# A change to a kernel

A Trainium2 kernel in Tile. Each change is traced through the code before it is run; then its result is given, and at the end why.

## The inputs

From the reference program:

~~~python
D_MODEL = 1024
BATCH = 1
SEQ = 512
DEPTH = 2
D_MIX = D_MODEL
CHUNK = 128
A_GROUPS = 4
A_WIDTH = D_MIX // 4
A_HEAD = A_WIDTH // A_GROUPS
B_GROUPS = 4
B_WIDTH = D_MIX // 4
CONV_W = 3
C_HEADS = 4
C_WIDTH = D_MIX // 2
C_HEAD = C_WIDTH // C_HEADS
ROPE_BASE = 10000.0
D_PROJ = 2 * A_WIDTH + 3 * B_WIDTH + 4 * C_WIDTH
D_FF = 2816
MACARON = 0.5
EPS = 1e-6
N_EVEN = (DEPTH + 1) // 2
N_ODD = DEPTH // 2
POOL_DIM = D_MODEL // 2
POOL_WINDOWS = (2, 4, 8, 16)
N_POOL_GROUPS = len(POOL_WINDOWS)
POOL_GROUP_DIM = POOL_DIM // N_POOL_GROUPS
MLA_HEADS = 8
QK_NOPE_DIM = 64
QK_ROPE_DIM = 32
QK_DIM = QK_NOPE_DIM + QK_ROPE_DIM
V_HEAD_DIM = 64
Q_LORA_RANK = 256
KV_LORA_RANK = 128
Q_BLOCK = 128
EVEN_IN_DIM = POOL_DIM + Q_LORA_RANK + KV_LORA_RANK + QK_ROPE_DIM
EVEN_MIX_DIM = POOL_DIM + MLA_HEADS * V_HEAD_DIM
LRU_WIDTH = D_MODEL
LRU_HEADS = 4
LRU_HEAD_DIM = LRU_WIDTH // LRU_HEADS
CONV_WIDTH = 4
LRU_C = 8.0
MEM_TOKENS = 256
MEM_HEADS = 4
RMS_EPS = 1e-6
def setup_inputs(seed=0):
    out = dict(first_inputs(seed))
    for name, value in second_inputs(seed + 1).items():
        if name != "x":
            out[name + "_2"] = value
    return out
def setup_inputs(seed=0):
    import zlib
    import numpy as np
    out = dict(_drawn_inputs(seed))
    spreads = {}
    factors = {'ev_norm_2': 4.138,
     'ev_pool_scale_2': 4.693,
     'ev_q_norm_2': 8.0,
     'ev_kv_norm_2': 8.0,
     'od_norm_2': 4.72,
     'od_b_rgate_2': 8.0,
     'od_b_igate_2': 8.0,
     'xa_norm_x_2': 8.0,
     'xa_norm_mem_2': 8.0,
     'ffn_norm_2': 3.138,
     'final_norm_2': 2.792}
    for name, (base, spread) in spreads.items():
        noise = np.random.default_rng([zlib.crc32(name.encode()), seed]).standard_normal(out[name].shape)
        drawn = base * np.exp(spread * noise) if base else spread * noise
        out[name] = __import__('jax').numpy.asarray(drawn.astype(out[name].dtype))
    for name, factor in factors.items():
        out[name] = (out[name] * factor).astype(out[name].dtype)
    return out
~~~

## The kernel

This version passes the check below. Parts that the changes do not touch are left out, as marked.

~~~python
import math
from contextlib import ExitStack
import numpy as np
import concourse.bass as bass
import concourse.tile as tile
from concourse import mybir
from concourse._compat import with_exitstack
F32 = mybir.dt.float32
F32R = mybir.dt.float32r
BF16 = mybir.dt.bfloat16
I32 = mybir.dt.int32
AF = mybir.ActivationFunctionType
ALU = mybir.AluOpType
AX = mybir.AxisListType
P = 128
S = 512
D = 1024
KC = D // P
NF = 22
PARTS = (range(0, 8), range(8, 15), range(15, 22))
M = 256
EPS = 1e-6
WINDOWS = (2, 4, 8, 16)
PAD = 16
_COLS = {}
_NCOL = 0
def _add_col(name, n):
    global _NCOL
    _COLS[name] = _NCOL
    _NCOL += n
for _l in range(2):
    for _n in ("ffn1", "mix", "ffn2"):
        _add_col(f"{_n}{_l}", 8)
    _add_col(f"vn{_l}", 2)
    _add_col(f"conv{_l}", 6)
    _add_col(f"gn{_l}", 4)
    _add_col(f"xax{_l}", 8)
    _add_col(f"xam{_l}", 8)
    _add_col(f"ffn{_l}", 8)
for _n, _k in (
    ("final", 8), ("ev", 8), ("ps", 4), ("qn", 2), ("kvn", 1), ("od", 8), ("oconv", 32),
    ("ocb", 8), ("obr", 8), ("obi", 8), ("lam", 8), ("final2", 8),
):
    _add_col(_n, _k)
@with_exitstack
def kernel_body(ctx: ExitStack, tc: tile.TileContext, A, out):
    nc = tc.nc
    V, SC, T, G = nc.vector, nc.scalar, nc.tensor, nc.gpsimd
    MUL, ADD, SUB, MAX, MIN = ALU.mult, ALU.add, ALU.subtract, ALU.max, ALU.min
    cp = ctx.enter_context(tc.tile_pool(name="cp", bufs=1))
    wp = ctx.enter_context(tc.tile_pool(name="wp", bufs=1))
    pp = ctx.enter_context(tc.tile_pool(name="pp", bufs=1))
    sp = ctx.enter_context(tc.tile_pool(name="sp", bufs=2))
    ps_p = ctx.enter_context(tc.tile_pool(name="ps_p", bufs=8, space=bass.MemoryType.PSUM))
    uid = [0]
    lab = ['i']
    def nm(s):
        uid[0] += 1
        return f"{s}_{lab[0]}_{uid[0]}"
    def page(tag, dt=F32, n=S):
        return pp.tile([P, n], dt, tag=tag, name=nm(tag))
    def scr(i, n=S):
        return sp.tile([P, n], F32, tag=f"s{i}", name=nm(f"s{i}"))
    def small(tag, n, bufs=2):
        return sp.tile([P, n], F32, tag=tag, name=nm(tag), bufs=bufs)
    def psum(n=S):
        return ps_p.tile([P, n], F32, tag="ps", name=nm("ps"))
    def const(name, n, dt=F32):
        t = cp.tile([P, n], dt, tag=name, name=name)
        nc.sync.dma_start(t, A[name])
        return t
    x = [cp.tile([P, S], F32, tag=f"x{k}", name=f"x{k}") for k in range(KC)]
    nc.sync.dma_start(x[0], A["x"][:, 0, :])
    cols = const("cols", _NCOL)
    ones = cp.tile([P, P], F32, tag="ones", name="ones")
    G.memset(ones, 1.0)
    late = {}
    def col(name, i=0):
        j = _COLS[name] + i
        return cols[:, j:j + 1]
    def load_late():
        for n, k in (("c_ident", P), ("c_rope", 3), ("c_corr", 4 * PAD)):
            late[n] = const(n, k)
        neg = scr(0, P)
        nc.sync.dma_start(neg, A["c_neg"])
        for n, src in (("ident16", late["c_ident"]), ("neg16", neg)):
            late[n] = cp.tile([P, P], BF16, tag=n, name=n)
            V.tensor_copy(late[n], src)
    def tt(o, a, b, op):
        V.tensor_tensor(o, a, b, op=op)
    def weight(src, n):
        raw = wp.tile([P, 1024], F32, tag="wr", name=nm("wr"), bufs=3)
        nc.sync.dma_start(raw[:, :n], src)
        hi = wp.tile([P, 1024], F32R, tag="wh", name=nm("wh"), bufs=5)
        lo = wp.tile([P, 1024], F32R, tag="wl", name=nm("wl"), bufs=5)
        SC.activation(hi[:, :n], raw[:, :n], AF.Copy)
        tt(lo[:, :n], raw[:, :n], hi[:, :n].bitcast(F32), SUB)
        return hi, lo
    def split(hi, lo, src):
        SC.activation(hi, src, AF.Copy)
        tt(lo, src, hi.bitcast(F32), SUB)
    def split_scaled(hi, lo, src, g):
        SC.activation(hi, src, AF.Identity, scale=g)
        V.scalar_tensor_tensor(lo, src, g, hi.bitcast(F32), op0=MUL, op1=SUB)
    def mm3(ps, a, b, start, stop):
        T.matmul(ps, lhsT=a[0], rhs=b[0], start=start, stop=False)
        T.matmul(ps, lhsT=a[0], rhs=b[1], start=False, stop=False)
        T.matmul(ps, lhsT=a[1], rhs=b[0], start=False, stop=stop)
    def mm(ps, a, b, start=True, stop=True):
        T.matmul(ps, lhsT=a, rhs=b, start=start, stop=stop)
    def chunk(w, k, n=P, base=0):
        return w[0][:, base + k * n:base + (k + 1) * n], w[1][:, base + k * n:base + (k + 1) * n]
    early = []
    def project(srcs, rhs, kcs, n=S):
        ws = [early.pop(0) if early else weight(s, len(kcs) * P) for s in srcs]
        pss = [psum(n) for _ in srcs]
        for i, k in enumerate(kcs):
            for w, ps in zip(ws, pss):
                mm3(ps, chunk(w, k), rhs[k], i == 0, i == len(kcs) - 1)
        return pss
    def project_rows(src2, lhs, toks):
        pss = [psum(256) for _ in toks]
        for half in range(2):
            w = weight(src2[half], 1024)
            for t, ps in zip(toks, pss):
                for k4 in range(4):
                    k = half * 4 + k4
                    a = (lhs[k][0][:, t * P:(t + 1) * P], lhs[k][1][:, t * P:(t + 1) * P])
                    mm3(ps, a, chunk(w, k4, 256), k == 0, k == KC - 1)
        return pss
    def project_steps(src, rhs, kcs, step, done):
        w, ps = weight(src, len(kcs) * P), psum()
        for i, k in enumerate(kcs):
            mm3(ps, chunk(w, k), rhs[k], i == 0, i == len(kcs) - 1)
            if i == len(kcs) - 1:
                done(ps)
            elif i % step == step - 1:
                yield
    class Pipe:
        def __init__(self):
            self.live = []
        def round(self, unit=None):
            self.live = [u for u in self.live if next(u, self) is not self]
            if unit is not None and next(unit, self) is not self:
                self.live.append(unit)
        def flush(self):
            while self.live:
                self.round()
    def rsqrt_of(o, v, t0, t1, y0):
        SC.activation(y0, v, AF.Abs_reciprocal_sqrt)
        V.scalar_tensor_tensor(t0, v, -0.5, y0, op0=MUL, op1=MUL)
        tt(t1, t0, y0, MUL)
        V.scalar_tensor_tensor(o, t1, 1.5, y0, op0=ADD, op1=MUL)
    class Norm:
        def __init__(self, dim, n=S):
            self.dim, self.n, self.acc = dim, n, None
        def add(self, src):
            if self.acc is None:
                self.acc = sp.tile([P, self.n], F32, tag="acc", name=nm("acc"), bufs=1)
                SC.activation(self.acc, src, AF.Square)
            else:
                sq = scr(0, self.n)
                SC.activation(sq, src, AF.Square)
                if self.pool:
                    G.tensor_tensor(self.acc, sq, self.acc, op=ADD)
                else:
                    tt(self.acc, self.acc, sq, ADD)
        done = None
        pool = False
        def get(self):
            if self.done is None:
                self.done = self.finish()
            return self.done
        def finish(self, o=None):
            n = self.n
            ps = psum(n)
            mm(ps, ones, self.acc)
            v, y0, t0, t1 = scr(0, n), scr(1, n), scr(2, n), scr(3, n)
            V.tensor_scalar(v, ps, 1.0 / self.dim, EPS, op0=MUL, op1=ADD)
            if o is None:
                o = sp.tile([P, S], F32, tag="rstd", name=nm("rstd"), bufs=2)[:, :n]
            rsqrt_of(o, v, t0, t1, y0)
            return o
    def to_cols(r, n, tag="rcol"):
        ps = psum(n)
        for j in range(n):
            mm(ps[:, j:j + 1], r[:, j * P:(j + 1) * P], late["c_ident"][:, 0:1])
        o = small(tag, n)
        V.tensor_copy(o, ps)
        return o
    def xg_tile(k, part, dt=F32R, n=S):
        return pp.tile([P, n], dt, tag=f"X{k}{part}", name=nm("xg"))
    def a_tile(k):
        return (pp.tile([P, S], F32R, tag=f"A{k}h", name=nm("ah")),
                pp.tile([P, S], F32R, tag=f"A{k}l", name=nm("al")))
    class State:
        xg = None
        norm = None
    st = State()
    def norm_chunk(k, gname, pool=False):
        if k == 0:
            st.norm = Norm(D)
            st.norm.pool = pool
            st.xg = [None] * KC
        if gname is not None:
            st.xg[k] = (xg_tile(k, "h"), xg_tile(k, "l"))
            split_scaled(st.xg[k][0], st.xg[k][1], x[k], col(gname, k))
        st.norm.add(x[k])
    def x_update(m, ps, coef, gname):
        V.scalar_tensor_tensor(x[m], ps, coef, x[m], op0=MUL, op1=ADD)
        norm_chunk(m, gname)
    def pair_steps(srcs, ys, kcs):
        ws, pss = [weight(s, KC * P) for s in srcs], [psum() for _ in srcs]
        for i, k in enumerate(kcs):
            for w, ps in zip(ws, pss):
                mm3(ps, chunk(w, k), ys[k], i == 0, i == len(kcs) - 1)
            yield pss
    def project_out(src, ys, kcs, gname, first=None, hook=None):
        lab[0] = lab[0] + "O"
        first = first or pair_steps(src[:2], ys, kcs)
        for pss in first:
            pass
        for m, ps in enumerate(pss):
            x_update(m, ps, 1.0, gname)
        for m in range(2, KC):
            if m == KC - 1 and hook is not None:
                hook()
            ps, = project([src[m]], ys, kcs)
            x_update(m, ps, 1.0, gname)
        return st.norm
    def final_norm(gname, r, k):
        V.scalar_tensor_tensor(x[k], x[k], col(gname, k), r.get(), op0=MUL, op1=MUL)
    def phase(n):
        lab[0] = n
    def ffn(rstd, w_gate, w_up, w_down, coef, gname, hook=None):
        base = lab[0]
        for pi, part in enumerate(PARTS):
            lab[0] = base + f"gu{pi}"
            if pi == 1 and hook is not None:
                hook()
            ys = []
            for i, f in enumerate(part):
                pg, pu = project([w_gate[f], w_up[f]], st.xg, range(KC))
                r = rstd.get()
                gs, sl, us, a = scr(0), scr(1), scr(2), scr(3)
                tt(gs, pg, r, MUL)
                SC.activation(sl, gs, AF.Silu)
                tt(us, pu, r, MUL)
                tt(a, us, sl, MUL)
                y = a_tile(i)
                split(y[0], y[1], a)
                ys.append(y)
            n = len(part)
            lab[0] = base + f"dn{pi}"
            for m in range(KC):
                ps, = project([w_down[m][:, part[0] * P:(part[-1] + 1) * P]], ys, range(n))
                if pi < len(PARTS) - 1:
                    V.scalar_tensor_tensor(x[m], ps, coef, x[m], op0=MUL, op1=ADD)
                else:
                    x_update(m, ps, coef, gname)
        return st.norm
    def first_mixer(l, rstd):
        w = A["w_in"][l]
        wv = A["w_in_v"][l]
        ys = [None] * KC
        vtok = [page(f"P{12 + j}") for j in range(4)]
        pss = project_rows(wv[1], st.xg, range(4))
        rstd = rstd.get()
        first_qk = project([w[10], w[14]], st.xg, range(KC))
        rcol = to_cols(rstd, 4)
        crs, srs = page("P0"), page("P1")
        for name, t in (("c_cos", crs), ("c_sin", srs)):
            c = scr(0)
            nc.sync.dma_start(c, A[name])
            tt(t, c, rstd, MUL)
        def values(half, pss):
            for j in range(4):
                SC.activation(vtok[j][:, half * 256:(half + 1) * 256], pss[j], AF.Identity,
                              scale=rcol[:, j:j + 1])
        values(0, pss)
        def rotated(ps, tag):
            a, b, o = scr(0), scr(1), page(tag)
            tt(a, ps, crs, MUL)
            tt(b[0:64], ps[64:128], srs[64:128], MUL)
            tt(b[64:128], ps[0:64], srs[0:64], MUL)
            tt(o, a, b, ADD)
            return o
        def retention(h):
            e = h % 2
            dec = page(f"P{16 + e}")
            nc.sync.dma_start(dec, A["c_dec"][h])
            pq, pk = first_qk if h == 0 else project([w[10 + h], w[14 + h]], st.xg, range(KC))
            qT = rotated(pq, f"P{2 + 2 * e}")
            kT = rotated(pk, f"P{3 + 2 * e}")
            pg, = project([w[22 + h]], st.xg, range(KC))
            gs, sg = scr(0), page(f"P{6 + e}")
            tt(gs, pg, rstd, MUL)
            SC.activation(sg, gs, AF.Silu)
            yield
            b0, b1 = page("B0", n=1024), page("B1", n=1024)
            sc = [b0[:, 0:512], b0[:, 512:896], b1[:, 0:256], b1[:, 512:640]]
            for j in range(4):
                n = S - j * P
                ps = psum(n)
                mm(ps, kT[:, j * P:(j + 1) * P], qT[:, j * P:])
                tt(sc[j], ps, dec[:, :n], MUL)
# ... lines 307 to 329 left out
        def gate_values():
# ... lines 331 to 347 left out
            wsr = pp.tile([P, S], F32, tag="A0h", name=nm("wsr"))
            ws, bb = (sp.tile([P, S], F32, tag="zq", name=nm("ws"), bufs=2) for _ in range(2))
# ... lines 350 to 404 left out
        pipe = Pipe()
# ... lines 406 to 412 left out
    def padded(tag):
        z = sp.tile([P, PAD + S], F32, tag=tag, name=nm(tag), bufs=2)
        G.memset(z[:, :PAD], 0.0)
        return z
    def inv_std(mv, n):
        v, y0, t0, t1, o = (small(f"iv{i}", 16) for i in range(5))
        V.tensor_scalar(v[:, :n], mv[:, 1:2 * n:2], EPS, None, op0=ADD)
        rsqrt_of(o[:, :n], v[:, :n], t0[:, :n], t1[:, :n], y0[:, :n])
        return o
    def mem_prep(l):
        raws, mg = [], []
        for i in range(2):
            t = page(f"B{i}", n=1024)
            nc.sync.dma_start(t.rearrange("p (k m) -> p k m", k=4), A["mem"][:, 4 * i:4 * i + 4, :])
            raws.append(t)
        acc = page("P15")
        for k in range(KC):
            raw = raws[k // 4][:, (k % 4) * M:(k % 4 + 1) * M]
            hl = page(f"P{k}", F32R)
            pair = (hl[:, 0:M], hl[:, M:2 * M])
            split_scaled(pair[0], pair[1], raw, col(f"xam{l}", k))
            mg.append(pair)
            if k % 2:
                two = raws[k // 4][:, (k % 4 - 1) * M:(k % 4 + 1) * M]
                if k == 1:
                    SC.activation(acc, two, AF.Square)
                else:
                    sq = page("P14")
                    SC.activation(sq, two, AF.Square)
                    tt(acc, acc, sq, ADD)
        ps = psum(M)
        mm(ps, ones, acc[:, :M], True, False)
        mm(ps, ones, acc[:, M:], False, True)
        a, b = page("P12"), page("P13")
        v, y0, t0, t1 = a[:, :M], a[:, M:], b[:, :M], b[:, M:]
        V.tensor_scalar(v, ps, 1.0 / D, EPS, op0=MUL, op1=ADD)
        r = page("B0", n=1024)[:, :M]
        rsqrt_of(r, v, t0, t1, y0)
        return mg, r
    def mem_kv(l, mg, r):
        rcol = to_cols(r, 2, "mcol")
        kk = [page(f"P{12 + i}") for i in range(4)]
        K = [kk[c // 2][:, (c % 2) * M:(c % 2 + 1) * M] for c in range(KC)]
        vv = [[page(f"P{16 + 2 * i + j}") for j in range(2)] for i in range(2)]
        kv[l] = (K, vv)
        for c in range(KC):
            ps, = project([A["xa_k"][l][c]], mg, range(KC), M)
            tt(K[c], ps, r, MUL)
            yield
        for q in range(4):
            pss = project_rows(A["xa_v"][l][q], mg, range(2))
            for i in range(2):
                SC.activation(vv[i][q // 2][:, (q % 2) * 256:(q % 2 + 1) * 256], pss[i], AF.Identity,
                              scale=rcol[:, i:i + 1])
            yield
    kv = {}
    def softmax_rows(ps, e):
        nb, sm, rc = (small(t, 1, 4) for t in ("nb", "sm", "rc"))
        V.reduce_max(out=nb, in_=ps, axis=AX.X, negate=True)
        SC.activation(e, ps, AF.Exp, bias=nb, accum_out=sm)
        V.reciprocal(rc, sm)
        V.tensor_scalar(e, e, rc, None, op0=MUL)
    def cross(l, rstd, gname):
        K, vv = kv[l]
        q, ys = {}, [None] * KC
        def query(c):
            def done(ps):
                q[c] = page(f"P{c}")
                V.scalar_tensor_tensor(q[c], ps, 1.0 / 16.0, rstd.get(), op0=MUL, op1=MUL)
            yield from project_steps(A["xa_q"][l][c], st.xg, range(KC), 4, done)
        def queries():
            for c in range(KC):
                yield from query(c)
                yield
        def unit(h, t, pT):
            ps = psum(M)
            for d in range(2):
                mm(ps, q[2 * h + d][:, t * P:(t + 1) * P], K[2 * h + d], d == 0, d == 1)
            e = scr(t % 2, M)
            softmax_rows(ps, e)
            yield
            yield
            pt = psum(M)
            for m in range(2):
                T.transpose(pt[:, m * P:(m + 1) * P], e[:, m * P:(m + 1) * P], late["c_ident"])
            SC.activation(
                pT.rearrange("p (m q) -> p m q", m=2)[:, :, t * P:(t + 1) * P],
                pt.rearrange("p (m q) -> p m q", m=2), AF.Copy)
            if t == 3:
                yield
                for d in range(2):
                    c = 2 * h + d
                    po = psum()
                    for m in range(2):
                        mm(po, vv[m][c // 4][:, (c % 4) * P:(c % 4 + 1) * P], pT[:, m * S:(m + 1) * S],
                           m == 0, m == 1)
                    ys[c] = a_tile(c)
                    split(ys[c][0], ys[c][1], po)
        qs = queries()
        for _ in range(5):
            next(qs, None)
        pipe = Pipe()
        for h in range(4):
            pT = page(f"B{h % 2}", n=1024)
            for t in range(4):
                pipe.round(unit(h, t, pT))
                next(qs, None)
        first = pair_steps(A["xa_o"][l][:2], ys, range(KC))
        for _ in range(3):
            next(first)
            next(first)
            pipe.round()
        return project_out(A["xa_o"][l], ys, range(KC), gname, first)
    def rotary_table():
        pos, ang, k0, k1 = scr(0), scr(1), scr(2), scr(3)
        posi = sp.tile([P, S], I32, tag="zq", name=nm("posi"), bufs=2)
        nc.sync.dma_start(posi, A["pos"])
        V.tensor_copy(pos, posi)
        V.tensor_scalar(ang, pos, late["c_rope"][:, 0:1], None, op0=MUL)
        V.tensor_scalar(k0, ang, 1.0 / (2.0 * math.pi), late["c_rope"][:, 1:2], op0=MUL, op1=ADD)
        big = 1.5 * 2.0 ** 23
        V.tensor_scalar(k1, k0, big, big, op0=ADD, op1=SUB)
        rem = 2.0 * math.pi
        for bits in (7, 7, 7, None):
            c = rem if bits is None else math.floor(rem * 2.0 ** (bits - 1 - math.floor(math.log2(rem)))) \
                / 2.0 ** (bits - 1 - math.floor(math.log2(rem)))
            rem -= c
            V.scalar_tensor_tensor(ang, k1, -c, ang, op0=MUL, op1=ADD)
        V.tensor_scalar(ang, ang, late["c_rope"][:, 2:3], 3.1415925, op0=ADD, op1=MIN)
        V.tensor_scalar(ang, ang, -3.1415925, None, op0=MAX)
        tab = sp.tile([P, PAD + S], F32, tag="zp", name=nm("tab"), bufs=2)[:, :S]
        SC.activation(tab, ang, AF.Sin)
        return tab
    def even_mixer(rstd, tab, gname):
        w = A["ev_w_in"]
        pcq = project([w[4], w[5]], st.xg, range(KC))
        rstd = rstd.get()
        nq = Norm(256)
        cq = []
        for c in range(2):
            t = scr(1)
            tt(t, pcq[c], rstd, MUL)
            pair = (page(f"P{5 + 2 * c}", F32R), page("P6" if c == 0 else "P0", F32R))
            split_scaled(pair[0], pair[1], t, col("qn", c))
            nq.add(t)
            cq.append(pair)
        pkv, pkr0 = project([w[6], w[7]], st.xg, range(KC))
        t = scr(1)
        tt(t, pkv, rstd, MUL)
        ckb = page("B0", F32R, 1024)
        ck = (ckb[:, 0:S], ckb[:, S:2 * S])
        split_scaled(ck[0], ck[1], t, col("kvn"))
        nkv = Norm(128)
        nkv.add(t)
        ktab, kt = scr(1), scr(2)
        tt(ktab, tab, rstd, MUL)
        tt(kt, pkr0, ktab, MUL)
        ys = [None] * KC
        pw = page("B1", n=1024)
        nc.sync.dma_start(pw[:, :512], A["pool_w"])
        nc.sync.dma_start(pw[:, 512:512 + P], A["c_dup"])
        def pool_in(g, ps):
            u = pp.tile([P, S], F32, tag=f"A{g}h", name=nm("u"))
            tt(u, ps, rstd, MUL)
            return u
        def pool(g, u):
            cur, step = u, 1
            while step < WINDOWS[g]:
                nxt = sp.tile([P, S], F32, tag="zq", name=nm("zq"), bufs=2)
                G.tensor_copy(nxt[:, :step], cur[:, :step])
                G.tensor_tensor(nxt[:, step:], cur[:, step:], cur[:, :S - step], op=ADD)
                cur, step = nxt, 2 * step
            G.tensor_tensor(cur[:, :PAD], cur[:, :PAD], late["c_corr"][:, g * PAD:(g + 1) * PAD], op=MUL)
            V.scalar_tensor_tensor(u, cur, 1.0 / WINDOWS[g], u, op0=MUL, op1=SUB)
        def pool_out(g, pooled):
            ps = psum()
            mm(ps, pw[:, g * P:(g + 1) * P], pooled)
            ys[g] = a_tile(g)
            split_scaled(ys[g][0], ys[g][1], ps, col("ps", g))
# ... lines 592 to 605 left out
        def latent_values():
            wv = weight(A["kv_v"], 512)
            for j in range(4):
                ps = psum()
                mm3(ps, (ck[0][:, j * P:(j + 1) * P], ck[1][:, j * P:(j + 1) * P]),
                    (wv[0][:, :512], wv[1][:, :512]), True, True)
                vt.append(xg_tile(1 + j // 2, "hl"[j % 2], F32))
                SC.activation(vt[j], ps, AF.Identity, scale=rkc[:, j:j + 1])
            kh.extend(xg_tile(0, e, F32) for e in "hl")
            for t in kh[2:]:
                SC.activation(t[64:128], kh[0][64:128], AF.Copy)
        wk = weight(A["kv_k"], 512)
        qh, po, wqs = {}, {}, {}
        def prepare(h):
# ... lines 620 to 630 left out
            qh[h] = pp.tile([P, S], F32, tag=("A6h", "A6l", "A7h", "A7l")[h % 4], name=nm("qh"))
            tt(qh[h], pq, qtab, MUL)
        def unit(pr, t):
            n = (t + 1) * P
            if 2 * n <= S:
                ps = psum(2 * n).rearrange("p (e k) -> p e k", e=2)
                pss = [ps[:, 0], ps[:, 1]]
            else:
                pss = [psum(n), psum(n)]
            for e in range(2):
                h = 2 * pr + e
                mm(pss[e], qh[h][:, t * P:n], kh[h % 4][:, :n], True, False)
                mm(pss[e][:, t * P:n], late["ident16"], late["neg16"], False, True)
            nb, sm, rc = (small(g, 2, 4) for g in ("nb2", "sm2", "rc2"))
            if 2 * n <= S:
                V.reduce_max(out=nb, in_=ps, axis=AX.X, negate=True)
            else:
                for e in range(2):
                    V.reduce_max(out=nb[:, e:e + 1], in_=pss[e], axis=AX.X, negate=True)
            exs = [scr(e, n) for e in range(2)]
            for e in range(2):
                SC.activation(exs[e], pss[e], AF.Exp, bias=nb[:, e:e + 1], accum_out=sm[:, e:e + 1])
            V.reciprocal(rc, sm)
            for e in range(2):
                V.tensor_scalar(exs[e], exs[e], rc[:, e:e + 1], None, op0=MUL)
            yield
            yield
            if 2 * n <= S:
                pt = psum(2 * n)
                pts = [pt[:, :n], pt[:, n:]]
            else:
                pts = [psum(n), psum(n)]
            for e in range(2):
                for j in range(t + 1):
                    T.transpose(pts[e][:, j * P:(j + 1) * P], exs[e][:, j * P:(j + 1) * P], late["c_ident"])
            if 2 * n <= S:
                both = scr(2)
                SC.activation(both[:, :2 * n], pt, AF.Copy)
                pt = [both[:, :n], both[:, n:2 * n]]
            else:
                pt = [scr(2, n), scr(3, n)]
                for e in range(2):
                    SC.activation(pt[e], pts[e], AF.Copy)
            yield
            if pr not in po:
                po[pr] = psum()
            for j in range(t + 1):
                for e in range(2):
                    h = 2 * pr + e
                    mm(po[pr][64 * e:64 * e + 64, t * P:n], vt[j][:, h * 64:(h + 1) * 64],
                       pt[e][:, j * P:(j + 1) * P], j == 0, j == t)
            if t == 1:
                ys[4 + pr] = a_tile(4 + pr)
                split(ys[4 + pr][0], ys[4 + pr][1], po[pr])
        prepare(0)
        prepare(1)
        last = project_steps(w[3], st.xg, range(KC), 4, lambda ps: pu.append(pool_in(3, ps)))
        next(last)
        pipe = Pipe()
        for pr in range(4):
            for i, t in enumerate((3, 0, 2, 1)):
                pipe.round(unit(pr, t))
                if pr == 0 and i == 0:
                    next(last, None)
                    latent_values()
                if i in (1, 2) and pr < 3:
                    prepare(2 * pr + 1 + i)
                if i == 1 and pr < 2:
                    pool(2 * pr, pu[2 * pr])
                    pool(2 * pr + 1, pu[2 * pr + 1])
                if i == 3 and 1 <= pr < 3:
                    pool_out(2 * pr - 2, pu[2 * pr - 2])
                    pool_out(2 * pr - 1, pu[2 * pr - 1])
        first = pair_steps(A["ev_w_out"][:2], ys, range(KC))
        for _ in range(3):
            next(first)
            next(first)
            pipe.round()
        pipe.flush()
        return project_out(A["ev_w_out"], ys, range(KC), gname, first)
    def odd_mixer(rstd, gname):
        w = A["od_w_in"]
        posi = sp.tile([P, S], I32, tag="acc", name=nm("posi"), bufs=1)
        nc.sync.dma_start(posi, A["pos"])
        pos, reset = scr(0), page("P16")
        V.tensor_copy(pos, posi)
        V.tensor_scalar(reset, pos, 0.0, 1e33, op0=ALU.is_equal, op1=MUL)
        lam = cols[:, _COLS["lam"]:_COLS["lam"] + 8]
        a, e, z, z2, s8 = (small(f"lm{i}", 8, 1) for i in range(5))
        c8, c8n = small("c8", 8, 1), small("c8n", 8, 1)
        SC.activation(a, lam, AF.Abs)
        SC.activation(e, a, AF.Exp, scale=-1.0)
        V.tensor_scalar(a, e, 2.0, None, op0=ADD)
        V.reciprocal(z, a)
        tt(z, z, e, MUL)
        tt(z2, z, z, MUL)
        V.tensor_scalar(s8, z2, 1.0 / 19.0, 1.0 / 17.0, op0=MUL, op1=ADD)
        for i in (15, 13, 11, 9, 7, 5, 3, 1):
            tt(s8, s8, z2, MUL)
            V.tensor_scalar(s8, s8, 1.0 / i, None, op0=ADD)
        tt(s8, s8, z, MUL)
        V.tensor_scalar(a, lam, -1.0, 0.0, op0=MUL, op1=MAX)
        V.scalar_tensor_tensor(s8, s8, 2.0, a, op0=MUL, op1=ADD)
        V.tensor_scalar(c8, s8, -8.0, -1e-30, op0=MUL, op1=MIN)
        V.tensor_scalar(c8n, c8, -1.0, None, op0=MUL)
        xt = [page(f"P{i}") for i in (4, 5, 6, 7, 12, 13, 14, 15)]
        ys = [None] * KC
        def branch(h):
            cs = (2 * h, 2 * h + 1)
            for c, ps in zip(cs, project([w[8 + c] for c in cs], st.xg, range(KC))):
                z = padded("zp")
                tt(z[:, PAD:], ps, rstd.get(), MUL)
                for i in range(4):
                    src = z[:, PAD - 3 + i:PAD - 3 + i + S]
                    wcol = col("oconv", 8 * i + c)
                    if i == 0:
                        V.tensor_scalar(xt[c], src, wcol, col("ocb", c), op0=MUL, op1=ADD)
                    else:
                        V.scalar_tensor_tensor(xt[c], src, wcol, xt[c], op0=MUL, op1=ADD)
                ys[c] = a_tile(c)
                split(ys[c][0], ys[c][1], xt[c])
            yield
            yield
            wg = weight(A["od_gates"][h], 1024)
            ri = []
            for gate in range(2):
                for m in range(2):
                    ps = psum()
                    for k in range(2):
                        mm3(ps, chunk(wg, 4 * gate + 2 * m + k), ys[2 * h + k], k == 0, k == 1)
                    if h % 2 == 0:
                        t = page(f"P{2 * gate + m}")
                    elif gate + m < 2:
                        t = page(f"P{17 + 2 * gate + m}")
                    else:
                        t = sp.tile([P, S], F32, tag="zq", name=nm("zq"), bufs=2)
                    SC.activation(t, ps, AF.Sigmoid, bias=col("obi" if gate else "obr", 2 * h + m))
                    ri.append(t)
            pgs = project([w[c] for c in cs], st.xg, range(KC))
            ge = page(f"B{h % 2}", n=1024)
            th, a2, m2 = {}, {}, {}
            aa = {}
            for m in range(2):
                c, r, i = 2 * h + m, ri[m], ri[2 + m]
                G.tensor_tensor(r, r, reset, op=ADD)
                G.tensor_tensor(i, i, xt[c], op=MUL)
                aa[m], th[m], a2[m], m2[m] = scr(0), scr(1), scr(2), scr(3)
                SC.activation(aa[m], r, AF.Exp, scale=c8[:, c:c + 1])
                SC.activation(th[m], r, AF.Tanh, scale=c8n[:, c:c + 1])
                SC.activation(a2[m], aa[m], AF.Square)
                V.scalar_tensor_tensor(m2[m], a2[m], 1.0, th[m], op0=ADD, op1=MUL)
                V.tensor_scalar(m2[m], m2[m], 0.0, None, op0=MAX)
            for m in range(2):
                c, i = 2 * h + m, ri[2 + m]
                SC.activation(m2[m], m2[m], AF.Sqrt)
                tt(i, i, m2[m], MUL)
                V.tensor_tensor_scan(xt[c], aa[m], i, 0.0, op0=MUL, op1=ADD)
            for m in range(2):
                c, i = 2 * h + m, ri[2 + m]
                gs = scr(3)
                tt(gs, pgs[m], rstd.get(), MUL)
                SC.activation(ge[:, m * S:(m + 1) * S], gs, AF.Gelu_apprx_tanh)
                tt(i, ge[:, m * S:(m + 1) * S], xt[c], MUL)
                ys[c] = a_tile(c)
                split(ys[c][0], ys[c][1], i)
        pipe = Pipe()
        for h in range(4):
            pipe.round(branch(h))
        first = pair_steps(A["od_w_out"][:2], ys, range(KC))
        while pipe.live:
            pipe.round()
        m = []
        return project_out(A["od_w_out"], ys, range(KC), gname, first, lambda: m.append(mem_prep(1))), m
    early += [weight(A["f1_gate"][0][0], 1024)]
    for k in range(1, KC):
        nc.sync.dma_start(x[k], A["x"][:, k, :])
        if k == 1:
            early += [weight(A["f1_up"][0][0], 1024)]
        norm_chunk(k - 1, "ffn10")
    norm_chunk(KC - 1, "ffn10")
    r = st.norm
    mem = []
    for l in range(2):
        phase(f"f1{l}")
        r = ffn(r, A["f1_gate"][l], A["f1_up"][l], A["f1_down"][l], 0.5, f"mix{l}",
                load_late if l == 0 else None)
        phase(f"mix{l}")
        r = first_mixer(l, r)
        phase(f"f2{l}")
        r = ffn(r, A["f2_gate"][l], A["f2_up"][l], A["f2_down"][l], 0.5, "ffn11" if l == 0 else None,
                (lambda: mem.append((mem_prep(0), rotary_table()))) if l == 1 else None)
    phase("kv0")
    steps = mem_kv(0, *mem[0][0])
    for _ in range(2):
        next(steps)
    for k in range(KC):
        final_norm("final", r, k)
        norm_chunk(k, "ev", True)
        next(steps)
    for _ in steps:
        pass
    r = st.norm
    for l in range(2):
        if l == 0:
            phase("ev")
            r = even_mixer(r, mem[0][1], "xax0")
        else:
            phase("od")
            r, m = odd_mixer(r, "xax1")
            phase("kv1")
            for i, _ in enumerate(mem_kv(1, *m[0])):
                if i == 0:
                    r.get()
        phase(f"xa{l}")
        r = cross(l, r, f"ffn{l}")
        phase(f"g{l}")
        r = ffn(r, A["g_gate"][l], A["g_up"][l], A["g_down"][l], 1.0, "od" if l == 0 else None)
    for k in range(KC):
        final_norm("final2", r, k)
        nc.sync.dma_start(out[:, k, :], x[k])
def _fm(w):
    k, m = w.shape
    return np.ascontiguousarray(w.reshape(k // P, P, m // P, P).transpose(2, 1, 0, 3)).reshape(m // P, P, k)
def _tm(w):
    m = w.shape[1]
    return np.ascontiguousarray(
        w.reshape(2, 4, P, m // 256, 256).transpose(3, 0, 2, 1, 4)).reshape(m // 256, 2, P, 1024)
def _pc(v):
    return v.reshape(-1, P).T
def _rows(v, n=P):
    return np.ascontiguousarray(np.broadcast_to(v.reshape(1, -1), (n, v.size)))
def _constants():
    c = {}
    c["c_ident"] = np.eye(P, dtype=np.float32)
    c["c_tri"] = np.triu(np.ones((P, P), np.float32))
    c["c_neg"] = np.where(np.arange(P)[None, :] <= np.arange(P)[:, None], 0.0, -1e30).astype(np.float32)
    dup = np.zeros((P, P), np.float32)
# ... lines 868 to 874 left out
    rope[64:, 0] = np.tile(inv, 4)
    phase = np.zeros(P)
    phase[:96] = math.pi / 2
    phase[96:112] = math.pi
    rope[:, 1] = phase / (2 * math.pi)
    rope[:, 2] = phase
    c["c_rope"] = rope
    corr = np.ones((4, PAD), np.float32)
    for g, w in enumerate(WINDOWS):
        corr[g] = w / np.minimum(np.arange(PAD) + 1, w)
# ... lines 885 to 901 left out
    def put(name, v):
        v = _pc(v)
        cols[:, _COLS[name]:_COLS[name] + v.shape[1]] = v
# ... lines 905 to 927 left out
    def each(f, w):
        return np.stack([f(v) for v in w])
# ... lines 930 to 966 left out
def kernel(**inputs):
# ... lines 968 to 972 left out
    for name, a in arrays.items():
        feed[f"in_{name}_dram"] = a
        aps[name] = nc.dram_tensor(f"in_{name}_dram", a.shape, mybir.dt.from_np(a.dtype), kind="ExternalInput").ap()
    out = nc.dram_tensor("out_0_dram", (P, KC, S), F32, kind="ExternalOutput").ap()
# ... lines 977 to 982 left out
~~~

## The check

Each version is built for the chip and then run in the instruction-level simulator with its race detector on. The run must end, and the outputs must be finite and agree with the reference within bounds. A version can fail by a data race, a semaphore race, a deadlock, NaN or inf, wrong values, a read of memory that it has not written, or a refusal by the build. The simulator fills memory that was never written with NaN and refuses most reads of bytes that still belong to an earlier tile. Tile gives a tile its slot at its first write; tiles of one tag take their slots in the order in which the code first writes them, while other ready work may be reordered; a deadlock over slots is found when the kernel is built. The race detector takes semaphore waits and drains, with what follows from them, as order. Queue order serves between TensorE's matmuls and transposes, except in the row-tile case below; on another engine it does not order a compute instruction's write after an earlier compute instruction's read, whatever the distance. It also counts as data races, when nothing orders them, two engines on one PSUM bank and 32-partition quadrant, reads included; two matmuls from different row tiles of one tiling mode into one bank and quadrant; and two Pool instructions in which different Q7 cores both read or both write the same 16 partitions, the cores being counted from each operand's start partition. A wait on an engine's compute instruction covers its earlier compute instructions. Most reads of SBUF or PSUM bytes last written under another tensor's name are refused, padding included.

## Change 1, to the kernel above

~~~diff
--- before.py
+++ after.py
@@ -1,5 +1,6 @@
 import math
 from contextlib import ExitStack
+from functools import partial
 import numpy as np
 import concourse.bass as bass
 import concourse.tile as tile
@@ -20,6 +21,8 @@
 PARTS = (range(0, 8), range(8, 15), range(15, 22))
 M = 256
 EPS = 1e-6
+FINAL_POOL = 3
+FINAL_M = 4
 WINDOWS = (2, 4, 8, 16)
 PAD = 16
 _COLS = {}
@@ -72,8 +75,11 @@
     x = [cp.tile([P, S], F32, tag=f"x{k}", name=f"x{k}") for k in range(KC)]
     nc.sync.dma_start(x[0], A["x"][:, 0, :])
     cols = const("cols", _NCOL)
-    ones = cp.tile([P, P], F32, tag="ones", name="ones")
-    G.memset(ones, 1.0)
+    one = scr(0, P)
+    G.memset(one, 1.0)
+    ones_r = cp.tile([P, P], F32R, tag="ones", name="ones")
+    V.tensor_copy(ones_r, one)
+    ones = ones_r.bitcast(F32)
     late = {}
     def col(name, i=0):
         j = _COLS[name] + i
@@ -88,13 +94,18 @@
             V.tensor_copy(late[n], src)
     def tt(o, a, b, op):
         V.tensor_tensor(o, a, b, op=op)
-    def weight(src, n):
+    def weight(src, n, cuts=(), between=None):
         raw = wp.tile([P, 1024], F32, tag="wr", name=nm("wr"), bufs=3)
-        nc.sync.dma_start(raw[:, :n], src)
+        cuts = list(zip((0,) + cuts, cuts + (n,)))
+        for a, b in cuts:
+            nc.sync.dma_start(raw[:, a:b], src[:, a:b])
         hi = wp.tile([P, 1024], F32R, tag="wh", name=nm("wh"), bufs=5)
         lo = wp.tile([P, 1024], F32R, tag="wl", name=nm("wl"), bufs=5)
-        SC.activation(hi[:, :n], raw[:, :n], AF.Copy)
-        tt(lo[:, :n], raw[:, :n], hi[:, :n].bitcast(F32), SUB)
+        for a, b in cuts:
+            SC.activation(hi[:, a:b], raw[:, a:b], AF.Copy)
+            tt(lo[:, a:b], raw[:, a:b], hi[:, a:b].bitcast(F32), SUB)
+            if a == 0 and between is not None:
+                between()
         return hi, lo
     def split(hi, lo, src):
         SC.activation(hi, src, AF.Copy)
@@ -174,7 +185,13 @@
         def finish(self, o=None):
             n = self.n
             ps = psum(n)
-            mm(ps, ones, self.acc)
+            if o is not None:
+                mm(ps, ones, self.acc)
+            else:
+                hi, lo = (sp.tile([P, n], F32R, tag=f"s{i}", name=nm("sh")) for i in (1, 2))
+                split(hi, lo, self.acc)
+                mm(ps, ones_r, hi, True, False)
+                mm(ps, ones_r, lo, False, True)
             v, y0, t0, t1 = scr(0, n), scr(1, n), scr(2, n), scr(3, n)
             V.tensor_scalar(v, ps, 1.0 / self.dim, EPS, op0=MUL, op1=ADD)
             if o is None:
@@ -232,7 +249,7 @@
         V.scalar_tensor_tensor(x[k], x[k], col(gname, k), r.get(), op0=MUL, op1=MUL)
     def phase(n):
         lab[0] = n
-    def ffn(rstd, w_gate, w_up, w_down, coef, gname, hook=None):
+    def ffn(rstd, w_gate, w_up, w_down, coef, gname, hook=None, end=None):
         base = lab[0]
         for pi, part in enumerate(PARTS):
             lab[0] = base + f"gu{pi}"
@@ -252,8 +269,14 @@
                 ys.append(y)
             n = len(part)
             lab[0] = base + f"dn{pi}"
+            if pi == len(PARTS) - 1 and end is not None:
+                tc.keep_in_program_order(SC.preload_act_table(AF.Abs_reciprocal_sqrt))
             for m in range(KC):
-                ps, = project([w_down[m][:, part[0] * P:(part[-1] + 1) * P]], ys, range(n))
+                src = w_down[m][:, part[0] * P:(part[-1] + 1) * P]
+                if pi == len(PARTS) - 1 and m >= KC - FINAL_M and end is not None:
+                    end(m, weight(src, n * P), ys, n)
+                    continue
+                ps, = project([src], ys, range(n))
                 if pi < len(PARTS) - 1:
                     V.scalar_tensor_tensor(x[m], ps, coef, x[m], op0=MUL, op1=ADD)
                 else:
@@ -473,12 +496,25 @@
         V.reciprocal(rc, sm)
         V.tensor_scalar(e, e, rc, None, op0=MUL)
     def cross(l, rstd, gname):
-        K, vv = kv[l]
+        raw, vv = kv[l]
         q, ys = {}, [None] * KC
+        K = []
+        for c in range(KC):
+            kt = pp.tile([P, S], F32R, tag=f"A{4 + c // 2}{'hl'[c % 2]}", name=nm("kt"))
+            K.append((kt[:, :M], kt[:, M:]))
+            split(*K[c], raw[c])
+        vh = {}
+        def values(h):
+            pair = [page(f"P{12 + 2 * (h % 2) + i}", F32R) for i in range(2)]
+            vh[h] = [t.rearrange("p (m d) -> p m d", m=2) for t in pair]
+            for m in range(2):
+                split(vh[h][0][:, m], vh[h][1][:, m], vv[m][h // 2][:, (h % 2) * 256:(h % 2 + 1) * 256])
         def query(c):
             def done(ps):
-                q[c] = page(f"P{c}")
-                V.scalar_tensor_tensor(q[c], ps, 1.0 / 16.0, rstd.get(), op0=MUL, op1=MUL)
+                q[c] = (page(f"P{2 * (c % 4)}", F32R), page(f"P{2 * (c % 4) + 1}", F32R))
+                t = scr(2)
+                V.scalar_tensor_tensor(t, ps, 1.0 / 16.0, rstd.get(), op0=MUL, op1=MUL)
+                split(*q[c], t)
             yield from project_steps(A["xa_q"][l][c], st.xg, range(KC), 4, done)
         def queries():
             for c in range(KC):
@@ -487,7 +523,8 @@
         def unit(h, t, pT):
             ps = psum(M)
             for d in range(2):
-                mm(ps, q[2 * h + d][:, t * P:(t + 1) * P], K[2 * h + d], d == 0, d == 1)
+                qd = q[2 * h + d]
+                mm3(ps, (qd[0][:, t * P:(t + 1) * P], qd[1][:, t * P:(t + 1) * P]), K[2 * h + d], d == 0, d == 1)
             e = scr(t % 2, M)
             softmax_rows(ps, e)
             yield
@@ -495,17 +532,16 @@
             pt = psum(M)
             for m in range(2):
                 T.transpose(pt[:, m * P:(m + 1) * P], e[:, m * P:(m + 1) * P], late["c_ident"])
-            SC.activation(
-                pT.rearrange("p (m q) -> p m q", m=2)[:, :, t * P:(t + 1) * P],
-                pt.rearrange("p (m q) -> p m q", m=2), AF.Copy)
+            hi, lo = (o.rearrange("p (m q) -> p m q", m=2)[:, :, t * P:(t + 1) * P] for o in pT)
+            split(hi, lo, pt.rearrange("p (m q) -> p m q", m=2))
             if t == 3:
                 yield
                 for d in range(2):
                     c = 2 * h + d
                     po = psum()
                     for m in range(2):
-                        mm(po, vv[m][c // 4][:, (c % 4) * P:(c % 4 + 1) * P], pT[:, m * S:(m + 1) * S],
-                           m == 0, m == 1)
+                        mm3(po, [v[:, m, d * P:(d + 1) * P] for v in vh[h]],
+                            [o[:, m * S:(m + 1) * S] for o in pT], m == 0, m == 1)
                     ys[c] = a_tile(c)
                     split(ys[c][0], ys[c][1], po)
         qs = queries()
@@ -513,15 +549,19 @@
             next(qs, None)
         pipe = Pipe()
         for h in range(4):
-            pT = page(f"B{h % 2}", n=1024)
+            pT = (page("B0", F32R, 1024), page("B1", F32R, 1024))
+            values(h)
             for t in range(4):
                 pipe.round(unit(h, t, pT))
-                next(qs, None)
-        first = pair_steps(A["xa_o"][l][:2], ys, range(KC))
-        for _ in range(3):
-            next(first)
-            next(first)
-            pipe.round()
+                if h < 3:
+                    next(qs, None)
+                    continue
+                if t == 0:
+                    first = pair_steps(A["xa_o"][l][:2], ys, range(KC))
+                next(first)
+        pipe.round()
+        next(first)
+        pipe.flush()
         return project_out(A["xa_o"][l], ys, range(KC), gname, first)
     def rotary_table():
         pos, ang, k0, k1 = scr(0), scr(1), scr(2), scr(3)
@@ -718,7 +758,7 @@
         lam = cols[:, _COLS["lam"]:_COLS["lam"] + 8]
         a, e, z, z2, s8 = (small(f"lm{i}", 8, 1) for i in range(5))
         c8, c8n = small("c8", 8, 1), small("c8n", 8, 1)
-        SC.activation(a, lam, AF.Abs)
+        tc.keep_in_program_order(SC.activation(a, lam, AF.Abs))
         SC.activation(e, a, AF.Exp, scale=-1.0)
         V.tensor_scalar(a, e, 2.0, None, op0=ADD)
         V.reciprocal(z, a)
@@ -801,12 +841,13 @@
             pipe.round()
         m = []
         return project_out(A["od_w_out"], ys, range(KC), gname, first, lambda: m.append(mem_prep(1))), m
-    early += [weight(A["f1_gate"][0][0], 1024)]
+    early += [weight(A["f1_gate"][0][0], 1024, (256,), partial(norm_chunk, 0, "ffn10"))]
     for k in range(1, KC):
         nc.sync.dma_start(x[k], A["x"][:, k, :])
         if k == 1:
             early += [weight(A["f1_up"][0][0], 1024)]
-        norm_chunk(k - 1, "ffn10")
+        else:
+            norm_chunk(k - 1, "ffn10")
     norm_chunk(KC - 1, "ffn10")
     r = st.norm
     mem = []
@@ -830,6 +871,59 @@
     for _ in steps:
         pass
     r = st.norm
+    last_ws = []
+    def last_chunks(m, w, ys, n):
+        last_ws.append(w)
+        if m < KC - 1:
+            return
+        ms = range(KC - FINAL_M, KC)
+        for k in range(FINAL_POOL):
+            SC.activation(x[k], x[k], AF.Identity, scale=col("final2", k))
+        H = S // 2
+        sqs = {}
+        def product(i, m):
+            c = slice(i * H, (i + 1) * H)
+            ps = psum(H)
+            for k in range(n):
+                mm3(ps, chunk(last_ws[m - ms[0]], k), (ys[k][0][:, c], ys[k][1][:, c]), k == 0, k == n - 1)
+            tt(x[m][:, c], ps, x[m][:, c], ADD)
+            sqs[i] = scr(0, H)
+            SC.activation(sqs[i], x[m][:, c], AF.Square)
+            if m < KC - 1:
+                tt(st.norm.acc[:, c], st.norm.acc[:, c], sqs[i], ADD)
+        def norm(i):
+            ps = psum(H)
+            mm(ps, ones, st.norm.acc[:, i * H:(i + 1) * H], True, False)
+            mm(ps, ones, sqs[i], False, True)
+            v, y0, t0, t1 = scr(1, H), scr(2, H), scr(3, H), sqs[i]
+            o = sp.tile([P, S], F32, tag="rstd", name=nm("rstd"), bufs=2)[:, :H]
+            V.tensor_scalar(v, ps, 1.0 / D, EPS, op0=MUL, op1=ADD)
+            rsqrt_of(o, v, t0, t1, y0)
+            return o
+        def finish(i, o):
+            c = slice(i * H, (i + 1) * H)
+            if i == 0:
+                res = [wp.tile([P, 1024], F32, tag="wr", name=nm("wr"), bufs=3) for _ in range(2)]
+            else:
+                res = [page(f"B{j}", n=1024) for j in range(2)]
+            res = [r.rearrange("p (k t) -> p k t", k=4) for r in res]
+            for k in (*range(FINAL_POOL, KC), *range(FINAL_POOL)):
+                r = res[k // 4][:, k % 4]
+                if k < FINAL_POOL:
+                    G.tensor_tensor(r, x[k][:, c], o, op=MUL)
+                else:
+                    V.scalar_tensor_tensor(r, x[k][:, c], col("final2", k), o, op0=MUL, op1=MUL)
+                if k % 2:
+                    nc.sync.dma_start(out[:, k - 1:k + 1, c], res[k // 4][:, k % 4 - 1:k % 4 + 1])
+        for m in ms:
+            product(0, m)
+        product(1, ms[0])
+        o = norm(0)
+        for m in ms[1:]:
+            if m == ms[-1]:
+                finish(0, o)
+            product(1, m)
+        finish(1, norm(1))
     for l in range(2):
         if l == 0:
             phase("ev")
@@ -844,10 +938,8 @@
         phase(f"xa{l}")
         r = cross(l, r, f"ffn{l}")
         phase(f"g{l}")
-        r = ffn(r, A["g_gate"][l], A["g_up"][l], A["g_down"][l], 1.0, "od" if l == 0 else None)
-    for k in range(KC):
-        final_norm("final2", r, k)
-        nc.sync.dma_start(out[:, k, :], x[k])
+        r = ffn(r, A["g_gate"][l], A["g_up"][l], A["g_down"][l], 1.0, "od" if l == 0 else None,
+                end=last_chunks if l == 1 else None)
 def _fm(w):
     k, m = w.shape
     return np.ascontiguousarray(w.reshape(k // P, P, m // P, P).transpose(2, 1, 0, 3)).reshape(m // P, P, k)
~~~

### Trace

1. The diff, in order.
 - Constants `FINAL_POOL = 3`, `FINAL_M = 4`, and the `partial` import.
 - `ones`: a memset into an `s0` scratch, a V copy into the F32R tile `ones_r`, and an F32 view of it.
 - `weight`: loads and splits in `cuts`, with a `between` call after the first cut (tags `wr`, `wh`, `wl`).
 - `Norm.finish`: without `o`, splits `acc` into F32R tiles of tags `s1` and `s2`, then two matmuls.
 - `ffn`: a table preload, and `end(...)` for m = 4..7 of the last part.
 - `cross`: K split into `A4h`..`A7l`, values into `P12`..`P15`, q pairs in `P0`..`P7`, pT pair in `B0`/`B1`, new pipelining.
 - `odd_mixer`: one instruction pinned.
 - Start: `norm_chunk(0)` moves into the first weight.
 - End: `last_chunks` replaces the final loop. It holds four weights, computes halves of 256 columns, and uses `res` tiles in `wr` and `B0`/`B1`.

2. `ones`. Who writes it before the first read? G writes `one`, V copies all 128 columns into `ones_r`, and `ones` is a view of the same tile. 1.0 survives the rounding. The view has the form of `hi.bitcast(F32)`. Closed by `V.tensor_copy(ones_r, one)`.

3. `weight` cuts. With `(256,)` the list is (0,256),(256,1024). With `()` it is (0,n), so all columns up to n are written. `between` runs `norm_chunk(0, "ffn10")`, which reads x[0] and `cols`, both loaded above. In the loop k=1 skips, k=2 does chunk 1, k=7 does chunk 6, and the line after does chunk 7. Each chunk is done once, and chunk 0 first, which creates `st.norm`.

4. `Norm.finish`. Can `hi` in `s1` and then `y0` in `s1` exhaust two slots? `hi` is released by its matmul, which needs nothing later. In `cross`, `t = scr(2)` is created before `rstd.get()`, but its first write is the instruction that takes the result, so the order in `s2` is lo, t0, t.
 In `odd_mixer`, `posi` takes tag `acc` before the norm is read. Its release needs `hi` and `lo`, which come from `s1` and `s2`; the printed part of `odd_mixer` writes no tile of those tags first. `pos` is in `s0`, so no cycle appears.
 In `even_mixer` the `nq`/`nkv` finishing calls are in left-out lines. With `nq` finished first, `ktab` is dead after `kt`, leaving a slot in `s1`. The call lines themselves are unseen.

5. `cross`, queries. Each query takes two `next` calls. Five calls finish c=0 and c=1 and half of c=2. In h=0 the calls finish c=2 at t=0 and c=3 at t=2. q[4] is done after h=1, t=0, and overwrites P0/P1 (q[0]), whose four score reads were written in rounds 0..3. q[6] is done at h=2, t=0, over q[2], last read in round 7. q[7] is done at h=2, t=2, before round 12. Every head finds its pair.

6. `cross`, shared pT. Both heads now use B0 and B1 with one slot each: is pT(1) written before pT(0) is read? unit(0,3) starts in round 3, transposes in round 5, multiplies in round 6. unit(1,0) starts in round 4 and transposes in round 6, but `live` puts unit(0,3) first. So the reads precede the next first write.
 Values: h=2 rewrites P12/P13 before round 8, after the product of round 6; h=3 rewrites P14/P15 before round 12, after round 10. All raw K reads from P12..P15 stand at the top of `cross`.

7. `cross`, A tags and output. K[0..3] sit in A4 and A5, rewritten by ys[4] and ys[5] in round 14, after heads 0 and 1. K[4..7] sit in A6 and A7, rewritten in round 18 after head 3's scores. `first` reads ys[0..3] in rounds 12..15, ys[4] after round 16, and ys[5..7] after the flush. The value columns (h%2)*256 + d*128 equal the old (c%4)*128. In `split` of `pt`, V has one PSUM input and waits for SC's `hi`, so the two engines do not meet on the bank; the Trainium skill's PSUM page allows one PSUM tensor input per Vector instruction.

8. `ffn` end. n = 7. Chunks m = 0..3 go through `x_update`, so `acc` holds four squares. The four weights m = 4..7 fit in five `wh`/`wl` slots. Is `preload_act_table` or `keep_in_program_order` a builder hazard? Their behaviour is not printed; the Trainium skill does not say, and the verdict does not rest on it. Scaling x[0..2] by `final2` in place follows their squares in the code, and Tile tracks that.

9. `last_chunks`, norms. `product(0, 4..7)` adds squares m = 4..6 into the first half of `acc`; sqs[0] keeps m = 7. `product(1,4)` takes the other `s0` slot and gives it back. `norm(0)` multiplies `acc` and sqs[0], then reuses sqs[0] as `t1`, after the matmul read. `norm(1)` is alike. All eight squares are counted.

10. `finish`, by hand. For i=0, `res` is two fresh `wr` tiles of 1024, viewed as 4 x 256. The order is `(*range(FINAL_POOL, KC), *range(FINAL_POOL))`, so k = 3, 4, 5, 6, 7, 0, 1, 2.
 - k=3: V writes `res[0][:, 3]`. 3 is odd, so `nc.sync.dma_start(out[:, k - 1:k + 1, c], res[k // 4][:, k % 4 - 1:k % 4 + 1])` sends slots 2 and 3 to out chunks 2 and 3.
 - k=4, 5: slots 0, 1 of res[1], sent at k=5. k=6, 7: sent at k=7.
 - k=0, 1: G writes slots 0 and 1 of res[0], sent at k=1.
 - k=2: G writes `res[0][:, 2]`. 2 is even, so nothing is sent.

11. Who wrote `res[0][:, 2]` (columns 512..767) before the DMA of k=3? The tile is new at `finish(0)`; its first write is k=3's, columns 768..1023. Slot 2's only writer is k=2, last in the code. Could Tile move the DMA behind it? Dependencies follow the code's order, so the later G write waits for the DMA, not the reverse. The DMA reads 256 columns this tile has never written. The slot held an earlier raw weight, columns 0..895, so those bytes belong to an earlier tile. An even `FINAL_POOL` would have kept pairs together; 3 splits pair (2,3).

12. The second half. `finish(1)` uses B0/B1 pages, last written as pT in `cross`; its k=3 DMA reads the unwritten slot 2 likewise. Were neither read refused, out chunk 2 would be wrong in both halves, as no other DMA sends it.

13. Weighing. Steps 2 to 9 show no earlier fault in the printed lines; the unseen calls of step 4 and the two builder methods remain small doubts. Step 10's order is fixed Python and independent of schedule, so the read in step 11 is certain. The forecast is a refused read of bytes that still belong to another tile, at the first half's pair (2,3) output DMA.

Verdict before the run: it reads memory that it has not written, or goes out of bounds (chance of passing: 3 in 100).

### Result

The version read memory that it had not written, or went out of bounds.

~~~text
RuntimeError: Attempt to read data for sbuf tensor wr_g1dn2_4690_24432 (id: 3871) accessed memory that's potentially conflicting with
  - wr_g1dn2_4662_24218 (line 98, id: 3851)
~~~

## Trying a fix

Step 11 found this: wr_g1dn2_4690_24432 (id 3871) fits `res[0]` in `finish(0, o)`, and wr_g1dn2_4662_24218 (line 98, id 3851) fits an earlier raw weight. Each pair's DMA must follow both writes; moving only the send keeps `FINAL_POOL` at 3 and mends both halves.

~~~diff
--- before.py
+++ after.py
@@ -914,6 +914,7 @@
                 else:
                     V.scalar_tensor_tensor(r, x[k][:, c], col("final2", k), o, op0=MUL, op1=MUL)
-                if k % 2:
-                    nc.sync.dma_start(out[:, k - 1:k + 1, c], res[k // 4][:, k % 4 - 1:k % 4 + 1])
+                if k == FINAL_POOL - 1 or (k % 2 and k != FINAL_POOL):
+                    j = k - k % 2
+                    nc.sync.dma_start(out[:, j:j + 2, c], res[k // 4][:, j % 4:j % 4 + 2])
         for m in ms:
             product(0, m)
~~~

In the order 3, 4, 5, 6, 7, 0, 1, 2 the sends now fall at 5, 7, 1 and 2, each after both writes of its pair, so every output chunk leaves once per half. The DMA count stays four per half and no space is added. The last pair depends on V and G writes, which Tile tracks. A race or value fault hidden by the early stop is the remaining risk, and a small one. Chance of passing: 88 in 100.

The patched version passed the check.

The pass confirms that sending each pair after its second write clears the refusal, in both halves; the patched version was not run on a chip. It cures the fault: chunk 2 now leaves with data, and no needless wait is added. Given up is the early send at k=3, since pair (2, 3) now leaves last, behind the Pool writes. An even `FINAL_POOL` would be another place to mend, at the cost of changing the Pool share.

## Why change 1 failed

The deciding rule is the checker's: most reads of bytes that still belong to an earlier tile are refused, this DMA's included, and Tile's ordering supplies no write that the code places after the read. Before the change each DMA sent one chunk, `x[k]`, right after `final_norm` had written it.

A chip would be harmed: output chunk 2 would receive stale bytes in both halves, since k=2 triggers no later DMA (not run).

The trace in hindsight. Steps 10 and 11 decided it and hold: the order listed by hand, then the unwritten slot 2 at k=3. The failing run stopped in the first half, so it did not show the second half of step 12. The patched version also lacks the lost chunk 2 of that step. The doubts of steps 4 and 8, the left-out norm calls and the two builder methods, also stand in the patched version, which passed, so none fails this check.

To carry over. When a change reorders the writes of chunks that are sent in pairs, list the new order by hand and check that both members are written before each send and that every chunk is sent.
